# Hybrid block: delta-rule and stick-breaking attention heads, then a gated FFN

A Trainium2 kernel in raw Bass, and a series of changes to it. Each change is traced through the code, then its result is given.

One weight stream runs through the whole kernel: the sync queue loads chunks into the four `raw` slots, the scalar engine copies each quarter to `w_hi`, the vector engine forms `w_lo`, and the tensor engine multiplies the pair. Each engine except sync has its own `follow(place)`, which advances its part of this work to a numbered place, and the `PLACE` table says where the attention steps are fitted between its pieces. Banks `ps[0]` to `ps[3]` take the projections, while `ps[4]` to `ps[7]` serve transposes, the block inverses, the attention scores in `ZB` and part of the output projections. Counting semaphores order all of it: `hi_ready`, `lo_ready` and `piece_used` pace the weight ring, `bank_free` and `tok_evac` release PSUM banks, and named ones pass single results between engines.

## The inputs

The reference program's inputs, by name, type and shape:

~~~text
x: float32 [1, 256, 2048]
w_in: float32 [1, 2048, 7184]
sb_out_gain: float32 [1, 128]
dn_conv_w: float32 [1, 4, 3072]
dn_a_log: float32 [1, 8]
dn_dt_bias: float32 [1, 8]
dn_out_gain: float32 [1, 128]
w_out: float32 [1, 2048, 2048]
ln_mix_pre: float32 [1, 2048]
ln_mix_post: float32 [1, 2048]
w_up: float32 [1, 2048, 11264]
ffn_conv_w: float32 [1, 3, 11264]
ffn_conv_b: float32 [1, 11264]
w_down: float32 [1, 5632, 2048]
ln_ffn_pre: float32 [1, 2048]
ln_ffn_post: float32 [1, 2048]
~~~

## The kernel

This version passes the check below. Parts that the changes do not touch are left out, as marked.

~~~python
from contextlib import ExitStack
import numpy as np
import concourse.bass as bass
from concourse import mybir
P = 128
T = 256
D = 2048
KT = D // P
DFF = 5632
FT = DFF // P
HEADS = 8
NJ = T // P
EPS = 1e-6
QSCALE = float(P) ** -0.5
GROUP = 4
CHUNK_K = 4
CHUNK = 2048
RAW = 4
PIECE = CHUNK // 4
RING = 8
AHEAD = 6
BATCHES = 2
BH = HEADS // BATCHES
FEAT_GROUPS = 10
IN_GROUPS = 14
OUT_GROUPS = 4
SKIPPED = 4 * (IN_GROUPS - FEAT_GROUPS + OUT_GROUPS)
UP_STEPS = FT // GROUP
IN_CHUNKS = IN_GROUPS * 4
OUT_CHUNKS = OUT_GROUPS * 4
UP_CHUNKS = UP_STEPS * 8
NB = D // 512
DOWN_CHUNKS = NB * FT // 4
CHUNKS = IN_CHUNKS + OUT_CHUNKS + UP_CHUNKS + DOWN_CHUNKS
BASE = 16
LEVELS = 3
NBLK = P // BASE
UNITS = BH * NJ
ALL_UNITS = HEADS * NJ
GROUP_TILE = [0, 8, 16, 4, 12, 20, 32, 36, 40, 44]
CONV_GROUPS = 6
SILU_AT = [11, 10, 10, 15, 15, 15]
CONV_AT = [(4, 6, 8, 9)] + [(1, 3, 5, 7)] * 2 + [(1, 5, 9, 13)] * 3
def token_banks(g):
    return (2 * (g % 2), 2 * (g % 2) + 1)
def down_bank(c, j):
    return (4 + 2 * c + j) % 8
PLACE = {"ba": 14, "stat": 18, "gcum": 24, "grow": 26, "gload": 28}
for _b, _l in enumerate((44, 112)):
    for _g in range(2):
        PLACE["kt", _b, _g] = _l + _g
        PLACE["kk", _b, _g] = _l + _g
# ... lines 53 to 60 left out
        PLACE["turn", _b, _g] = _l + 39 + _g
    PLACE["store", _b] = _l + 11
    PLACE["load", _b] = _l + 13
    for _i in range(4):
        PLACE["dm", BH * _b + _i] = _l - 6 + _i
    PLACE["dexp", _b] = _l - 2
    for _i in range(BASE):
        PLACE["row", _b, _i] = _l + 21 + _i
    for _i in range(2 * LEVELS):
        PLACE["x", 2 * LEVELS * _b + _i] = _l + 41 + 9 * _i // 4
        PLACE["y", 2 * LEVELS * _b + _i] = _l + 44 + 9 * _i // 4
    for _name, _n in (("z0", 57), ("s", 59), ("o0", 59), ("ks", 61), ("qs", 61), ("z1", 63), ("o1", 65), ("rs", 67)):
        PLACE[_name, _b] = _l + _n
SB_PLACE = 181
for _r in range(BATCHES):
    _s = SB_PLACE + 19 * _r
    for _i in range(BH):
        PLACE["z", BH * _r + _i] = _s + _i // 2
        PLACE["sp", BH * _r + _i] = _s + 2 + _i
        PLACE["c", BH * _r + _i] = _s + 7 + _i // 2
        PLACE["av", BH * _r + _i] = _s + 11 + _i // 2
        PLACE["ot", BH * _r + _i] = _s + 16 + _i // 2
    PLACE["ln", _r] = _s + 4
    PLACE["att", _r] = _s + 8
    PLACE["sq", _r] = _s + 12
    PLACE["norm", _r] = _s + 13
PLACE["zmix", 0] = 211
PLACE["zturn", 0] = 214
def hybrid_block_kernel(nc, x, x_tok, wts, w_ba, pre_gains, post_gains, head_gains, dn_conv, dn_gate, ffn_cw, ffn_cb,
                        out):
    f32 = mybir.dt.float32
    f32r = mybir.dt.float32r
    ALU = mybir.AluOpType
    ACT = mybir.ActivationFunctionType
    ctx = ExitStack()
    with ctx:
        def sb(name, shape, dt=f32):
            return ctx.enter_context(nc.sbuf_tensor(name, shape, dt))
        def sem(name):
            return ctx.enter_context(nc.semaphore(name))
        xfeat = sb("xfeat", [P, KT, T])
        res = xfeat[:, :, :].rearrange("p k t -> p (k t)").rearrange("p (j d) -> p j d", j=NJ)
        raw = sb("raw", [P, RAW, CHUNK])
        w_hi = sb("w_hi", [P, RING, PIECE], f32r)
        w_lo = sb("w_lo", [P, RING, PIECE], f32r)
        half = sb("half", [P, 4, T])
        ident = sb("ident", [P, P])
        ones = sb("ones", [P, P])
        gains = sb("gains", [P, 2, KT])
        ssq = sb("ssq", [P, 2, NJ, NB])
        stat = sb("stat", [P, 4, NJ])
        dcw = sb("dcw", [P, 4, 24])
        fcw = sb("fcw", [P, 3, 2 * FT])
        fcb = sb("fcb", [P, 2 * FT])
        gate = sb("gate", [P, 3, HEADS])
        mark = sb("mark", [P, 4])
        token_scale = sb("token_scale", [P, 2, T])
        halfs = [half[:, i, :] for i in range(4)]
        base = (nc.sbuf_base + 63) // 64 * 64
        xhl = nc.alloc_sbuf_tensor_at("xhl", [P, KT, 2, T], f32r, offset=base)
        down = nc.alloc_sbuf_tensor_at("down", [P, NJ, D], f32, offset=base)
        down_gain = nc.alloc_sbuf_tensor_at("down_gain", [P, D], f32, offset=base + NJ * D * 4)
        down_sq = nc.alloc_sbuf_tensor_at("down_sq", [P, 4, 512], f32, offset=base + (NJ + 1) * D * 4)
        base += KT * 2 * T * 4
        room = (nc.sbuf_usable_end - base) // 4
        arena = nc.alloc_sbuf_tensor_at("arena", [P, room], f32, offset=base)
        act = nc.alloc_sbuf_tensor_at("ffn_act", [P, FT, 2, T], f32r, offset=base)
        mix = nc.alloc_sbuf_tensor_at("mix_hl", [P, KT, 2, T], f32r, offset=base)
        used = [0]
        def cut(n):
            a = used[0]
            used[0] += n
            assert used[0] <= room, (used[0], room)
            return arena[:, a:a + n]
# ... lines 135 to 147 left out
        triu = cut(P)
        kd = cut(BH * P).rearrange("p (i n) -> p i n", n=P)
        b0 = used[0]
        xb = cut(2 * 4 * P).rearrange("p (b u n) -> p b u n", b=2, n=P)
        bb = cut(2 * 4 * P).rearrange("p (b u n) -> p b u n", b=2, n=P)
        block_l = arena[:, b0:b0 + BASE * UNITS * BASE].rearrange("p (j u i) -> p j u i", j=BASE, i=BASE)
        osb = cut(UNITS * P).rearrange("p (u n) -> p u n", n=P)
        otok = [osb, bb.rearrange("p b u n -> p (b u) n")]
        squares = xb.rearrange("p b u n -> p (b u) n")
        grow = cut(P)[0:ALL_UNITS, :]
        hgains = cut(2 * P).rearrange("p (a n) -> p a n", n=P)
        col = cut(18 * ALL_UNITS).rearrange("p (a n) -> p a n", n=ALL_UNITS)
        conv = proj[:, 52:56, :]
        vtok = arena[:, 48 * T:56 * T].rearrange("p (j d) -> p j d", j=NJ)
        ztok = dm.rearrange("p h t -> p (h t)").rearrange("p (j d) -> p j d", j=NJ)
        xsq = arena[:, a0:a0 + D]
        xdiag = arena[:, a0 + D:a0 + D + T].rearrange("p (j c) -> p j c", j=NJ)
        wba = arena[:, 48 * T:48 * T + KT * 16].rearrange("p (k n) -> p k n", n=16)
        wba_hl = nc.alloc_sbuf_tensor_at("wba_hl", [P, KT, 2, 16], f32r, offset=base + 4 * 49 * T)
        out_gain = arena[:, 48 * T:56 * T]
        mixo = arena[:, 32 * T:48 * T].rearrange("p (j d) -> p j d", j=NJ)
        out_sq = arena[:, a0:a0 + 8 * 512].rearrange("p (n c) -> p n c", c=512)
        f0 = FT * 2 * T
        hsq = arena[:, a0:a0 + NJ * D].rearrange("p (j d) -> p j d", j=NJ)
        diag = arena[:, a0 + NJ * D:a0 + NJ * D + T].rearrange("p (j c) -> p j c", j=NJ)
        fhist = arena[:, f0:f0 + 4 * (T + 2)].rearrange("p (b t) -> p b t", b=4)
# ... lines 174 to 179 left out
        def c_(name, u):
            return col[:, name, u:u + 1]
        ps = [ctx.enter_context(nc.psum_tensor(f"bank{i}", [P, 512], f32)) for i in range(8)]
# ... lines 183 to 189 left out
        T_ = dict()
        def s(name):
            if name not in T_:
                T_[name] = sem(name)
            return T_[name]
        scratch = [nc.dram_tensor(f"base_rows{b}", (P, UNITS * BASE), f32, kind="Internal").ap() for b in range(BATCHES)]
        gate_rows = nc.dram_tensor("gate_rows", (ALL_UNITS, P), f32, kind="Internal").ap()
        spb = arena[:, a0:a0 + 4 * 1024].rearrange("p (b n) -> p b n", n=1024)
        SP = [spb[:, i, 0:384] for i in range(4)]
        AT = [spb[:, i, 384:768] for i in range(4)]
        SO_TOK = [spb[:, i, 768:1024] for i in range(4)]
        ZB = [ps[4], ps[5], ps[6], ps[7]]
        def flat(v):
            return v.rearrange("p u n -> p (u n)")
        state = flat(tmat[:, 4:8, :])
        v_new = [flat(ltri[:, 0:4, :]), flat(ltri[:, 4:8, :])]
        def half_columns(v, lv, side):
            w = BASE << lv
            if len(v.shape) == 3:
                return v.rearrange("p u (a b r) -> p u a b r", b=2, r=w)[:, :, :, side, :]
            return v.rearrange("p (a b r) -> p a b r", b=2, r=w)[:, :, side, :]
        def block_n(b):
            return slice(8 * b, 8 * b + 8)
        block = ctx.enter_context(nc.Block())
        NX = 4
        @block.sync
        def _(sp):
            for q in range(NX):
                sp.dma_start(xfeat[:, 4 * q:4 * q + 4, :], x[:, 4 * q:4 * q + 4, :]).then_inc(s(f"x_in{q}"), 16)
                sp.dma_start(raw[:, q, :], wts[q, :, :]).then_inc(raw_full[q], 16)
            with sp.Fori(1, CHUNKS // RAW) as i:
                for slot in range(RAW):
                    sp.wait_ge(lo_ready, i * (4 * RAW) + 4 * (slot + 1 - RAW))
                    sp.dma_start(raw[:, slot, :], wts[bass.ds(i * RAW + slot, 1), :, :].rearrange("a p n -> p (a n)")
                                 ).then_inc(raw_full[slot], 16)
            for j in range(NJ):
                for b in range(2):
                    sp.wait_ge(s("y_ready"), 2 * j + b + 1)
                    sp.dma_start(out[:, j, b * 1024:(b + 1) * 1024], res[:, j, b * 1024:(b + 1) * 1024]
                                 ).then_inc(out_done, 16)
            sp.wait_ge(out_done, 64)
        @block.gpsimd
        def _(pool):
            n = [0]
            def step(ins):
                n[0] += 1
                ins.then_inc(s("pool_step"), 1)
                pool.wait_ge(s("pool_step"), n[0])
            pool.memset(ones[:, :], 1.0).then_inc(s("const_ready"), 1)
            step(pool.memset(ident[:, :], 0.0))
            pool.affine_select(out=ident[:, :], in_=ident[:, :], compare_op=ALU.not_equal, fill=1.0, base=0,
                               pattern=[[-1, P]], channel_multiplier=1).then_inc(s("const_ready"), 1)
            step(pool.memset(triu[:, :], 1.0))
            pool.affine_select(out=triu[:, :], in_=triu[:, :], compare_op=ALU.is_ge, fill=0.0, base=0,
                               pattern=[[1, P]], channel_multiplier=-1).then_inc(s("const_ready"), 1)
            step(pool.memset(pos_block[:, :], 1.0))
            m = pos_block.rearrange("p (b i) -> p b i", i=BASE)
# ... lines 247 to 261 left out
            at = [-1]
            def follow(place):
                while at[0] < place:
                    at[0] += 1
                    g, j = divmod(at[0] - 13, 16)
                    if j < GROUP and 0 <= g < FEAT_GROUPS:
                        n_ = 4 * g + j
                        pool.wait_ge(bank_free, n_ + 5)
                        if n_ == 0:
                            pool.wait_ge(s("x_scale"), 1)
                        tile = proj[:, GROUP_TILE[g] + j, :]
                        query = 1 if 32 <= GROUP_TILE[g] < 40 else 0
                        pool.tensor_tensor(tile, tile, token_scale[:, query, :], ALU.mult).then_inc(s("scaled"), 1)
            def each(v):
                return v.rearrange("p (a c) -> p a c", a=1).to_broadcast([P, 4, P])
# ... lines 277 to 300 left out
            def z_gain(b):
                for j in range(NJ):
                    pool.wait_ge(s("tok_evac"), 4 + 2 * b + j + 1)
                    v = ztok[:, j, 512 * b:512 * b + 512].rearrange("p (a c) -> p a c", c=P)
                    pool.tensor_tensor(v, v, each(hgains[:, 1, :]), ALU.mult).then_inc(s("z_gain"), 1)
# ... lines 306 to 349 left out
            UG = (IN_CHUNKS + OUT_CHUNKS) // 4
            def up_scale(g):
                for q in range(GROUP):
                    pool.wait_ge(bank_free, g * 4 + (q + 5 - SKIPPED))
                    tile = fhist[:, q, 2:2 + T]
                    pool.tensor_tensor(tile, tile, token_scale[:, 0, :], ALU.mult).then_inc(s("up_scaled"), 1)
# ... lines 356 to 370 left out
        def _(act_e):
            def split(g, i):
                slot, quarter = (i // 4) % RAW, i % 4
                if quarter == 0:
                    act_e.wait_ge(raw_full[slot], (g + i // 16) * 16 + 16)
                act_e.wait_ge(piece_used, g * 16 + (i + 1))
                nc.scalar.activation(w_hi[:, i % RING, :], raw[:, slot, quarter * PIECE:(quarter + 1) * PIECE], ACT.Copy
                                     ).then_inc(hi_ready, 1)
            def halves(n, j, b, used):
                act_e.wait_ge(piece_used, used)
                act_e.wait_ge(bank_free, n + 1)
                nc.scalar.activation(halfs[j % 4], ps[b][:, T:2 * T], ACT.Copy).then_inc(half_ready, 1)
            def group_halves(g, j, skipped):
                halves(g * 4 + (j - skipped), j, j, g * 16 + (RING + 12 + j + 1))
# ... lines 385 to 395 left out
            def token_evac(g):
                n_ = g - FEAT_GROUPS
                for j in range(NJ):
                    if j == 0:
                        act_e.wait_ge(s("tok_mm"), n_ + 1)
                    else:
                        act_e.wait_ge(piece_used, RING + 16 * (g + 1))
                    dst, func = (vtok, ACT.Copy) if n_ < 2 else (ztok, ACT.Silu)
                    nc.scalar.activation(dst[:, j, 512 * (n_ % 2):512 * (n_ % 2) + 512], ps[token_banks(g)[j]][:, :], func,
                                         scale=stat[:, 3, j:j + 1]).then_inc(s("tok_evac"), 1)
            at = [-1]
            def follow(place):
                while at[0] < place:
                    at[0] += 1
                    p = at[0]
                    g, r = divmod(p, 16)
                    if p < 16 * IN_GROUPS:
                        split(g, AHEAD + r)
                    if (p - 13) % 16 < GROUP and 13 <= p < 16 * FEAT_GROUPS + 1:
                        group_halves((p - 13) // 16, (p - 13) % 16, 0)
                    if 1 <= g <= CONV_GROUPS:
                        if r + 1 in CONV_AT[g - 1]:
                            conv_first(g - 1, CONV_AT[g - 1].index(r + 1))
                        if r == SILU_AT[g - 1]:
                            t0 = GROUP_TILE[g - 1]
                            act_e.wait_ge(s("conv_done"), 4 * g)
                            nc.scalar.activation(proj[:, t0:t0 + 4, :], conv[:, :, :], ACT.Silu).then_inc(s("silu_done"), 1)
                    if r == 0 and g > FEAT_GROUPS:
                        token_evac(g - 1)
# ... lines 425 to 427 left out
                if c:
                    act_e.wait_ge(s("silu_done"), c)
                nc.scalar.activation(conv[:, j, :], proj[:, t, :], ACT.Copy, scale=dcw[:, 3, t:t + 1]
                                     ).then_inc(s("conv_first"), 1)
            def input_hi(q):
                act_e.wait_ge(s(f"x_in{q}"), 16)
                for k in range(4 * q, 4 * q + 4):
                    nc.scalar.activation(xhl[:, k, 0, :], xfeat[:, k, :], ACT.Copy, scale=gains[:, 0, k:k + 1]
                                         ).then_inc(s("xn_hi"), 1)
            act_e.wait_ge(s("gains_in"), 16)
            input_hi(0)
            for i in range(4):
                split(0, i)
            input_hi(1)
            split(0, 4)
            split(0, 5)
            input_hi(2)
            follow(1)
            input_hi(3)
            follow(4)
            act_e.wait_ge(s("xn_lo"), KT)
            act_e.dma_start(res, x_tok).then_inc(s("x_tok_in"), 16)
            act_e.dma_start(fcw[:, :, :], ffn_cw).then_inc(s("ffn_in"), 16)
            act_e.dma_start(fcb[:, :], ffn_cb).then_inc(s("ffn_in"), 16)
            act_e.wait_ge(s("wba_in"), 16)
            nc.scalar.activation(wba_hl[:, :, 0, :], wba[:, :, :], ACT.Copy).then_inc(s("wba_hi"), 1)
            follow(12)
            act_e.wait_ge(s("x_tok_in"), 16)
            for j in range(NJ):
                if j:
                    act_e.wait_ge(s("x_sq"), j)
                nc.scalar.activation(xsq, res[:, j, :], ACT.Square, accum_out=stat[:, 3, j:j + 1]).then_inc(s("x_sq"), 1)
            act_e.wait_ge(s("row_inv"), 1)
            nc.scalar.activation(stat[:, 3, :], stat[:, 3, :], ACT.Sqrt).then_inc(s("row_root"), 1)
            n = [0]
            def step(ins):
                n[0] += 1
                ins.then_inc(s("act_step"), 1)
                act_e.wait_ge(s("act_step"), n[0])
# ... lines 467 to 478 left out
            follow(PLACE["grow"] + 1)
            act_e.wait_ge(s("grow_sb"), 1)
            act_e.dma_start(gate_rows, grow).then_inc(s("gate_rows_in"), 16)
            follow(PLACE["gload"] + 1)
            act_e.wait_ge(s("gate_rows_in"), 16)
            act_e.dma_start(dm.rearrange("p h t -> p (h t)"),
                            gate_rows.rearrange("(a n) t -> a (n t)", a=1).to_broadcast([P, HEADS * T])
                            ).then_inc(s("dm_in"), 16)
            for b in range(BATCHES):
                h0 = BH * b
                follow(PLACE["dexp", b] - 1)
                act_e.wait_ge(s("ddiff"), h0 + BH)
                nc.scalar.activation(dm[:, h0:h0 + BH, :], dm[:, h0:h0 + BH, :], ACT.Exp).then_inc(s("dexp"), 1)
                for g in range(2):
                    follow(PLACE["kt", b, g] + 1)
# ... lines 494 to 498 left out
                        u = 4 * g + r
                        tile = ps[4 + g][:, r * P:(r + 1) * P]
                        if r % 2 == 0:
                            nc.scalar.activation(kd[:, u // 2, :], tile, ACT.Copy, scale=c_(KE, 8 * b + u))
                        ins = nc.scalar.activation(qa[:, u, :], tile, ACT.Square, accum_out=c_(KK, 8 * b + u))
                    ins.then_inc(s("kt_sb"), 1)
                follow(PLACE["qa", b, 1])
                act_e.wait_ge(s("k_norm"), b + 1)
                nc.scalar.activation(col[:, KN, block_n(b)], col[:, KN, block_n(b)], ACT.Sqrt).then_inc(s("k_root"), 1)
                follow(PLACE["store", b])
                act_e.wait_ge(s("packed"), 2 * b + 2)
                act_e.dma_start(scratch[b], packed.rearrange("p u i -> p (u i)")).then_inc(s("scratch_in"), 16)
                follow(PLACE["load", b])
                act_e.wait_ge(s("scratch_in"), 16 * (b + 1))
                for jh in range(2):
                    rows_ = slice(jh * BASE // 2, (jh + 1) * BASE // 2)
                    act_e.dma_start(block_l[:, rows_].rearrange("p j u i -> p (j u i)"),
                                    scratch[b].rearrange("(n j) (o x) -> n o j x", j=BASE, o=1)[:, :, rows_, :].rearrange(
                                        "n o j x -> n o (j x)").to_broadcast([NBLK, BASE, BASE * UNITS * BASE // 2])
                                    ).then_inc(s(f"block_in{jh}"), 16)
                for g in range(2):
                    follow(PLACE["qt", b, g] + 1)
                    act_e.wait_ge(s("qt_mm"), 2 * b + g + 1)
                    for r in range(4):
                        u = 4 * g + r
                        ins = nc.scalar.activation(tmat[:, u, :], ps[4 + g][:, r * P:(r + 1) * P], ACT.Square,
                                                   accum_out=c_(QQ, 8 * b + u))
                    ins.then_inc(s("qt_sb"), 1)
                for g in range(2):
                    follow(PLACE["vt", b, g] + 1)
                    act_e.wait_ge(s("vt_mm"), 2 * b + g + 1)
                    act_e.wait_ge(s("k_root"), b + 1)
                    for r in range(4):
# ... lines 532 to 557 left out
                act_e.wait_ge(s("s_mm"), b + 1)
                nc.scalar.activation(state, ps[5][:, :], ACT.Copy).then_inc(s("s_sb"), 1)
                follow(PLACE["o0", b] + 1)
                act_e.wait_ge(s("o0_mm"), b + 1)
# ... lines 562 to 585 left out
            def sb_ln(h):
                act_e.wait_ge(s("sb_e"), h + 1)
                nc.scalar.activation(SP[h % BH], SP[h % BH], ACT.Ln, bias=1.0).then_inc(s("ln_ready"), 1)
            def sb_att(h):
                act_e.wait_ge(s("c_mm"), h + 1)
                if h >= BH:
                    act_e.wait_ge(s("av_mm"), h - BH + 1)
                nc.scalar.activation(AT[h % BH], ZB[h % BH][:, 0:384], ACT.Exp).then_inc(s("att_exp"), 1)
            def sb_square(h):
                act_e.wait_ge(s("av_mm"), h + 1)
# ... lines 596 to 599 left out
            def sb_hi(h):
                follow(PLACE["ot", h] + 1)
                act_e.wait_ge(s("ot_mm"), h + 1)
                nc.scalar.activation(mix[:, 4 + h, 0, :], ZB[h % BH][:, T:2 * T], ACT.Copy).then_inc(s("sb_hi"), 1)
            def z_hi(b, g):
                act_e.wait_ge(s("zturn_mm"), 2 * b + g + 1)
                slot = (12 if b else 0) + 2 * g
                nc.scalar.activation(mix[:, slot:slot + 2, 0, :],
                                     ps[2 * b + g].rearrange("p (i t) -> p i t", t=T), ACT.Copy).then_inc(s("z_hi"), 1)
# ... lines 609 to 633 left out
            UG = IN_GROUPS + OUT_GROUPS
# ... lines 635 to 675 left out
            UC = IN_CHUNKS + OUT_CHUNKS
            def gelu_tile(i, q):
                act_e.wait_ge(s("fconv_step"), i * 24 + (3 * q + 3))
                act_e.wait_ge(s("prod_ready"), i * 4 + (q + 1))
                nc.scalar.activation(gelu[:, q, :], fconv[:, q % 2, :], ACT.Gelu_apprx_tanh
                                     ).then_inc(s("gelu_done"), 1)
            def act_hi(i, q):
                act_e.wait_ge(s("prod_ready"), i * 4 + (q + 5))
                nc.scalar.activation(act[:, bass.ds(i * 4 + q, 1), 0, :].rearrange("p a t -> p (a t)"),
                                     prod[:, q % 2, :], ACT.Copy).then_inc(s("act_hi"), 1)
# ... lines 686 to 695 left out
            def gate_slots(i, g):
                with_work(g, lambda q: gelu_tile(i, q))
# ... lines 698 to 701 left out
            DC = UC + UP_CHUNKS
            def down_split(n):
                split(DC // 4 + n // 16, n % 16)
# ... lines 705 to 715 left out
            for q in range(GROUP):
                for n_ in range(AHEAD + (0 if q == 0 else 3 * q + 3), AHEAD + 3 * q + 6):
                    down_split(n_)
                act_hi(UP_STEPS - 1, q)
            act_e.wait_ge(piece_used, RING + 4 * DC)
            act_e.dma_start(down_gain[:, :], post_gains[1, :, :]).then_inc(s("down_gain_in"), 16)
            act_e.wait_ge(s("row_root"), 3)
# ... lines 723 to 732 left out
        def _(dve):
            V = nc.vector
            n = [0]
            def step(ins):
                n[0] += 1
                ins.then_inc(s("dve_step"), 1)
                dve.wait_ge(s("dve_step"), n[0])
            def split(g, i):
                slot, quarter = (i // 4) % RAW, i % 4
                dve.wait_ge(hi_ready, g * 16 + (i + 1))
                V.tensor_tensor(w_lo[:, i % RING, :], raw[:, slot, quarter * PIECE:(quarter + 1) * PIECE],
                                w_hi[:, i % RING, :].bitcast(f32), ALU.subtract).then_inc(lo_ready, 1)
            def added(n_, j, b, out_):
                dve.wait_ge(half_ready, n_ + 1)
                return V.tensor_tensor(out_, ps[b][:, 0:T], halfs[j % 4], ALU.add).then_inc(bank_free, 1)
            V.memset(mark[:, 0:1], 0.0).then_inc(bank_free, 4)
            V.memset(mark[:, 1:2], 0.0).then_inc(piece_used, RING)
            at = [-1]
            def conv_tile(c, j):
                n_ = 4 * c + j
                t = GROUP_TILE[c] + j
                dve.wait_ge(s("conv_first"), n_ + 1)
                for lag in range(1, 4):
                    if lag > 1:
                        dve.wait_ge(s("conv_step"), 2 * n_ + lag - 1)
                    V.scalar_tensor_tensor(conv[:, j, lag:T], proj[:, t, 0:T - lag], dcw[:, 3 - lag, t:t + 1],
                                           conv[:, j, lag:T], ALU.mult, ALU.add
                                           ).then_inc(s("conv_done") if lag == 3 else s("conv_step"), 1)
            def follow(place):
                while at[0] < place:
                    at[0] += 1
                    p = at[0]
                    g, r = divmod(p, 16)
                    if p < 16 * IN_GROUPS:
                        split(g, AHEAD + r)
                    if (p - 13) % 16 < GROUP and 13 <= p < 16 * FEAT_GROUPS + 1:
                        g_, j = divmod(p - 13, 16)
                        added(4 * g_ + j, j, j, proj[:, GROUP_TILE[g_] + j, :])
                    if 1 <= g <= CONV_GROUPS and r in CONV_AT[g - 1]:
                        conv_tile(g - 1, CONV_AT[g - 1].index(r))
            def input_lo(q):
                for k in range(4 * q, 4 * q + 4):
                    dve.wait_ge(s("xn_hi"), k + 1)
                    V.scalar_tensor_tensor(xhl[:, k, 1, :], xfeat[:, k, :], gains[:, 0, k:k + 1],
                                           xhl[:, k, 0, :].bitcast(f32), ALU.mult, ALU.subtract).then_inc(s("xn_lo"), 1)
            input_lo(0)
            for i in range(4):
# ... lines 780 to 784 left out
            follow(1)
            input_lo(3)
            follow(6)
            dve.wait_ge(s("wba_hi"), 1)
            V.tensor_tensor(wba_hl[:, :, 1, :], wba[:, :, :], wba_hl[:, :, 0, :].bitcast(f32), ALU.subtract
                            ).then_inc(s("wba_lo"), 1)
            dve.wait_ge(s("const_ready"), 2)
            step(V.tensor_reduce(block_row, ident[:, :].rearrange("p (b i) -> p i b", i=BASE),
                                 mybir.AxisListType.X, ALU.add))
            follow(12)
            dve.wait_ge(s("x_sq"), NJ)
            step(V.tensor_scalar(stat[:, 3, :], stat[:, 3, :], 1.0 / D, EPS, ALU.mult, ALU.add))
            V.reciprocal(stat[:, 3, :], stat[:, 3, :]).then_inc(s("row_inv"), 1)
            follow(14)
            dve.wait_ge(s("row_root"), 1)
            for j in range(NJ):
                V.tensor_scalar(xdiag[:, j, :], ident[:, :], stat[:, 3, j:j + 1], None, ALU.mult).then_inc(s("x_diag"), 1)
            follow(PLACE["stat"])
            dve.wait_ge(s("x_sum"), 1)
# ... lines 804 to 814 left out
            def per_head(v):
                return v.rearrange("p (h o) -> p h o", o=1).to_broadcast([P, HEADS, NJ])
            def by_head(name):
                return col[:, name, :].rearrange("p (h j) -> p h j", j=NJ)
# ... lines 819 to 832 left out
            dve.wait_ge(s("grow_mm"), 1)
            V.tensor_copy(grow, ps[6][0:ALL_UNITS, 2 * P:3 * P]).then_inc(s("grow_sb"), 1)
            for b in range(BATCHES):
                h0 = BH * b
                for h in range(h0, h0 + BH):
                    follow(PLACE["dm", h])
                    dve.wait_ge(s("dm_in"), 16)
                    for j in range(NJ):
                        v = dm[:, h, j * P:(j + 1) * P]
# ... lines 842 to 867 left out
                for g in range(2):
                    follow(PLACE["pack", b, g])
                    dve.wait_ge(s("masked"), 2 * b + g + 1)
                    V.tensor_reduce(packed[:, 4 * g:4 * g + 4, :],
                                    tmat[:, 4 * g:4 * g + 4, :].rearrange("p u (b i) -> p u i b", i=BASE),
                                    mybir.AxisListType.X, ALU.add).then_inc(s("packed"), 1)
                eye_row = block_row.rearrange("p (a i) -> p a i", a=1).to_broadcast([P, UNITS, BASE])
                if b:
                    dve.wait_ge(s("spread"), 2 * b)
                V.tensor_copy(base_cols[:, :, 0:1], eye_row[:, :, 0:1]).then_inc(s("base_row"), 1)
                step(V.tensor_copy(terms[:, :, :], eye_row))
                for i in range(1, BASE):
                    follow(PLACE["row", b, i])
                    if i == 1:
                        dve.wait_ge(s("block_in0"), 16 * (b + 1))
                    if i == BASE // 2 + 1:
                        dve.wait_ge(s("block_in1"), 16 * (b + 1))
                    dve.wait_ge(s("base_row"), BASE * b + i)
                    step(V.tensor_tensor(terms[:, :, 0:i], block_l.rearrange("p j u i -> p i u j")[:, i, :, 0:i],
                                         base_cols[:, :, 0:i], ALU.mult))
                    V.tensor_reduce(base_cols[:, :, i:i + 1].rearrange("p u o -> p (u o)"), terms[:, :, 0:i + 1],
                                    mybir.AxisListType.X, ALU.add).then_inc(s("base_row"), 1)
                i0 = 2 * LEVELS * b
                for i in range(i0, i0 + 2 * LEVELS):
                    g = i % 2
                    follow(PLACE["y", i])
# ... lines 894 to 923 left out
            def sb_softplus(h):
                follow(PLACE["sp", h] + 3)
                dve.wait_ge(s("ln_ready"), h + 1)
                V.scalar_tensor_tensor(SP[h % BH], ZB[h % BH][:, 0:384], 0.0, SP[h % BH], ALU.max, ALU.add
                                       ).then_inc(s("sp_ready"), 1)
# ... lines 929 to 972 left out
            UG = IN_GROUPS + OUT_GROUPS
# ... lines 974 to 978 left out
            def inverse(row):
                step(V.tensor_scalar(row, row, 1.0 / D, EPS, ALU.mult, ALU.add))
                V.reciprocal(row, row).then_inc(s("row_inv"), 1)
            def residual(src, row, j, a_, b_, ready):
                v, r_ = src[:, j, a_:b_], res[:, j, a_:b_]
                V.scalar_tensor_tensor(r_, v, stat[:, row, j:j + 1], r_, ALU.mult, ALU.add).then_inc(s(ready), 1)
            def hidden(c):
                for j in range(NJ):
                    residual(mixo, 0, j, c * 512, (c + 1) * 512, "h_ready")
# ... lines 988 to 1044 left out
            UC = IN_CHUNKS + OUT_CHUNKS
# ... lines 1046 to 1089 left out
            DC = UC + UP_CHUNKS
# ... lines 1091 to 1116 left out
        def _(pe):
            M = nc.tensor.matmul
            def tile_piece(g, r, skipped):
                q, j = divmod(r, GROUP)
                pe.wait_ge(lo_ready, g * 16 + (r + 1))
                if q == 0:
                    pe.wait_ge(bank_free, g * 4 + (j + 1 - skipped))
# ... lines 1124 to 1131 left out
            def group(g):
                for r in range(16):
                    tile_piece(g, r, SKIPPED)
            def token_piece(p, hl, banks, first, last_):
                pe.wait_ge(lo_ready, p + 1)
                for j in range(NJ):
                    bank, t = ps[banks[j]], slice(j * P, (j + 1) * P)
# ... lines 1139 to 1145 left out
            at = [0]
            def follow(place):
                while at[0] < min(place, 16 * IN_GROUPS):
                    g, r = divmod(at[0], 16)
                    at[0] += 1
                    if g == 0 and r % 4 == 0:
                        pe.wait_ge(s("xn_lo"), r + 4)
                    if g < FEAT_GROUPS:
                        tile_piece(g, r, 0)
                        continue
                    if r == 0 and g < FEAT_GROUPS + 2:
                        pe.wait_ge(bank_free, 4 * FEAT_GROUPS + 2 + 2 * (g - FEAT_GROUPS))
                    elif r == 0:
                        pe.wait_ge(s("tok_evac"), 2 * (g - FEAT_GROUPS - 1))
                    token_piece(16 * g + r, xhl[:, r, :, :], token_banks(g), r == 0, r == KT - 1)
            follow(PLACE["ba"])
# ... lines 1162 to 1170 left out
            follow(PLACE["stat"])
            pe.wait_ge(s("const_ready"), 1)
            pe.wait_ge(s("x_diag"), NJ)
            M(ps[4][:, 0:T], ones[:, :], xdiag.rearrange("p j c -> p (j c)"), start=True, stop=True).then_inc(s("x_sum"), 1)
            follow(PLACE["gcum"])
            pe.wait_ge(s("const_ready"), 3)
            pe.wait_ge(s("g_col"), 1)
            M(ps[6][:, 0:16], triu[:, :], col[:, GATE, :], start=True, stop=True)
            M(ps[6][:, 16:32], ones[:, :], col[:, GATE, :], start=True, stop=True).then_inc(s("gcum_mm"), 1)
            follow(PLACE["grow"])
            pe.wait_ge(s("const_ready"), 2)
            pe.wait_ge(s("ke_arg"), 1)
            nc.tensor.transpose(ps[6][0:ALL_UNITS, 2 * P:3 * P], col[:, GCUM, :], ident[:, :]).then_inc(s("grow_mm"), 1)
            def turn(src, bank, done):
                for r in range(4):
                    last = nc.tensor.transpose(bank[:, r * P:(r + 1) * P], src(r), ident[:, :])
                last.then_inc(s(done), 1)
            def x_mm(i):
                b, r = divmod(i, 2 * LEVELS)
                lv, g = divmod(r, 2)
                follow(PLACE["x", i])
                pe.wait_ge(s("b_ready"), i + 1)
                if lv:
                    pe.wait_ge(s("t_ready"), i - 1)
                else:
                    pe.wait_ge(s("t_base"), 2 * b + g + 1)
                if i >= 2:
                    pe.wait_ge(s("x_sb"), i - 1)
                for u in range(4):
                    last = M(ps[4 + g][:, u * P:(u + 1) * P], bb[:, g, u, :], tmat[:, 4 * g + u, :],
                             start=True, stop=True)
                last.then_inc(s("x_mm"), 1)
# ... lines 1203 to 1217 left out
            def each_head(bank, lhs, rhs, done):
                for i in range(BH):
                    last = M(bank[:, i * P:(i + 1) * P], lhs(i), rhs(i), start=True, stop=True)
                last.then_inc(s(done), 1)
            for b in range(BATCHES):
                h0 = BH * b
                i0 = 2 * LEVELS * b
                def chunk(kind, u):
                    h, j = h0 + u // 2, u % 2
                    return proj[:, 8 * kind + h, j * P:(j + 1) * P]
                for g in range(2):
# ... lines 1229 to 1238 left out
                    elif g == 0:
                        pe.wait_ge(s("grow_sb"), 1)
                    for r in range(4):
                        k_ = chunk(1, 4 * g + r)
# ... lines 1243 to 1270 left out
                def part(v):
                    return lambda i: v[:, i * P:(i + 1) * P]
                follow(PLACE["z0", b])
                pe.wait_ge(s("t_ready"), i0 + 2 * LEVELS)
                each_head(ps[4], lambda i: tmatT[:, 2 * i, :], lambda i: proj[:, 16 + h0 + i, 0:P], "z0_mm")
                follow(PLACE["s", b])
# ... lines 1277 to 1290 left out
            def sb_z(h):
                follow(PLACE["z", h])
                zb = ZB[h % BH]
                if h >= BH:
                    pe.wait_ge(s("sb_lo"), h - BH + 1)
                M(zb[:, 0:T], proj[:, 40 + h, 0:P], proj[:, 32 + h, :], start=True, stop=False, skip_group_check=True)
                M(zb[:, T:T + P], proj[:, 40 + h, P:T], proj[:, 32 + h, P:T], start=False, stop=True,
                  skip_group_check=True).then_inc(s("z_mm"), 1)
            def sb_c(h):
                follow(PLACE["c", h])
                zb, sp_ = ZB[h % BH], SP[h % BH]
                pe.wait_ge(s("sp_mask"), h + 1)
                M(zb[:, 0:T], tri, sp_[:, 0:T], start=False, stop=False, skip_group_check=True)
                M(zb[:, P:T], neg1, sp_[:, T:T + P], start=False, stop=False, skip_group_check=True)
                M(zb[:, T:T + P], tri, sp_[:, T:T + P], start=False, stop=True, skip_group_check=True
                  ).then_inc(s("c_mm"), 1)
            def sb_av(h):
                follow(PLACE["av", h])
                pe.wait_ge(s("att_mask"), h + 1)
                pe.wait_ge(s("tok_evac"), 4)
                zb, at_, hs = ZB[h % BH], AT[h % BH], slice(h * P, (h + 1) * P)
                M(zb[:, 0:P], at_[:, 0:P], vtok[:, 0, hs], start=True, stop=True)
                M(zb[:, P:T], at_[:, P:T], vtok[:, 0, hs], start=True, stop=False)
                M(zb[:, P:T], at_[:, T:T + P], vtok[:, 1, hs], start=False, stop=True).then_inc(s("av_mm"), 1)
            def sb_ot(h):
                follow(PLACE["ot", h])
# ... lines 1317 to 1321 left out
            def z_turn(b, g):
                pe.wait_ge(s("z_mix"), 2 * b + g + 1)
                turn(lambda r: otok[b][:, 4 * g + r, :], ps[2 * b + g], "zturn_mm")
            follow(SB_PLACE)
            pe.wait_ge(s("scaled"), 4 * FEAT_GROUPS)
            pe.wait_ge(s("o0_sb"), BATCHES)
            pe.wait_ge(s("v1_sb"), BATCHES)
            pe.wait_ge(s("o1_sb"), BATCHES)
            pe.wait_ge(s("qs_sb"), BATCHES)
            for r in range(BATCHES):
                heads = range(BH * r, BH * r + BH)
                for h in heads:
                    sb_z(h)
                pe.wait_ge(s("tri_ready"), 2)
                for h in heads:
                    sb_c(h)
                for h in heads:
                    sb_av(h)
                if r:
                    follow(PLACE["zturn", 0])
                    pe.wait_ge(s("tok_evac"), 6)
                    for g in range(2):
                        z_turn(0, g)
                for h in heads:
                    sb_ot(h)
            follow(16 * IN_GROUPS)
            def out_piece(c, k):
                token_piece(16 * (IN_GROUPS + c) + k, mix[:, k, :, :], (2 * c, 2 * c + 1), k == 0, k == KT - 1)
            for k in range(KT):
# ... lines 1351 to 1356 left out
                if k in (6, 7):
                    if k == 6:
                        pe.wait_ge(s("tok_evac"), 8)
                    z_turn(1, k - 6)
                out_piece(0, k)
# ... lines 1362 to 1364 left out
            UC = IN_CHUNKS + OUT_CHUNKS
            UG = UC // 4
            def hidden_t(c):
                pe.wait_ge(s("h_ready"), NJ * (c + 1))
                if c >= 2:
                    pe.wait_ge(s("hn_lo"), 4 * (c - 1))
                for i in range(2):
                    if c < 2:
                        pe.wait_ge(s("m_evac"), 2 * c + 6)
                    for kk in range(2):
                        for j in range(NJ):
                            k = 4 * c + 2 * i + kk
                            last = nc.tensor.transpose(ps[4 + 2 * (c % 2) + i][:, (2 * kk + j) * P:(2 * kk + j + 1) * P],
                                                       res[:, j, k * P:(k + 1) * P], ident[:, :])
                    last.then_inc(s("ht_mm"), 1)
            hidden_t(0)
            hidden_t(1)
            for q in range(4):
                pe.wait_ge(s("hn_lo"), 4 * q + 4)
                for r in range(4 * q, 4 * q + 4):
                    tile_piece(UG, r, SKIPPED)
                if q < 2:
                    hidden_t(q + 2)
            pe.wait_ge(s("h_diag"), NJ)
            M(ps[4][:, 0:T], ones[:, :], diag.rearrange("p j c -> p (j c)"), start=True, stop=True
# ... lines 1390 to 1392 left out
            DC = UC + UP_CHUNKS
# ... lines 1394 to 1404 left out
    def by_columns(w):
        k, n = w.shape
        return w.reshape(k // (CHUNK_K * P), CHUNK_K, P, n // 512, 4, P).transpose(3, 0, 2, 4, 1, 5
                                                                                  ).reshape(-1, P, CHUNK)
    def by_rows(w):
        k, n = w.shape
        return w.reshape(k // (4 * P), 4, P, n // 512, 512).transpose(3, 0, 2, 1, 4).reshape(-1, P, CHUNK)
    width = BH * P
    sb, dn = w_in[:, :3 * HEADS * P], w_in[:, 3 * HEADS * P:]
    def cols(w, part, b):
        a = (2 * part + b) * width
        return w[:, a:a + width]
# ... lines 1417 to 1424 left out
def kernel(**inputs):
# ... lines 1426 to 1450 left out
    for name, v in arrays.items():
        v = _np.ascontiguousarray(v)
        feed[f"in_{name}"] = v
        args.append(nc.dram_tensor(f"in_{name}", v.shape, _mybir.dt.from_np(v.dtype), kind="ExternalInput").ap())
    out = nc.dram_tensor("out_y", (P, NJ, D), _mybir.dt.float32, kind="ExternalOutput").ap()
# ... lines 1456 to 1460 left out
~~~

## The check

Each version is built for the chip and then run in the instruction-level simulator with its race detector on. The run must end, and the outputs must be finite and agree with the reference within bounds. A version can fail by a data race (a PSUM bank conflict among them), a semaphore race, a deadlock, NaN or inf, wrong values, a read of memory that it has not written, or a refusal by the build. The simulator fills memory that was never written with NaN and refuses most reads of bytes that still belong to an earlier tile.

## Change 1, to the kernel above

~~~diff
--- before.py
+++ after.py
@@ -1185,6 +1185,9 @@
                 for r in range(4):
                     last = nc.tensor.transpose(bank[:, r * P:(r + 1) * P], src(r), ident[:, :])
                 last.then_inc(s(done), 1)
+            def keep_warm(n_, spare, v):
+                for _ in range(n_):
+                    M(spare, xhl[:, 1, 0, 0:P], v, start=True, stop=True, skip_group_check=True)
             def x_mm(i):
                 b, r = divmod(i, 2 * LEVELS)
                 lv, g = divmod(r, 2)
@@ -1333,6 +1336,9 @@
                 for h in heads:
                     sb_z(h)
                 pe.wait_ge(s("tri_ready"), 2)
+                follow(PLACE["c", BH * r])
+                for h in heads[0:2]:
+                    keep_warm(9, ZB[h % BH][:, 3 * P:4 * P], xhl[:, 0, 0, 0:P])
                 for h in heads:
                     sb_c(h)
                 for h in heads:
@@ -1377,6 +1383,8 @@
                             last = nc.tensor.transpose(ps[4 + 2 * (c % 2) + i][:, (2 * kk + j) * P:(2 * kk + j + 1) * P],
                                                        res[:, j, k * P:(k + 1) * P], ident[:, :])
                     last.then_inc(s("ht_mm"), 1)
+            pe.wait_ge(s("m_evac"), 1)
+            keep_warm(14, ps[0][:, :], xhl[:, 0, :, :].rearrange("p a t -> p (a t)"))
             hidden_t(0)
             hidden_t(1)
             for q in range(4):
~~~

This change adds a `keep_warm` helper of discarded `start=True` matmuls and calls it on columns 384:512 of two `ZB` banks before each round's `sb_c`, and on `ps[0]` before `hidden_t(0)`. Two things are to be checked: whether `sb_c`'s `start=False` matmuls still add to the scores `sb_z` left in those `ZB` banks, and whether `ps[0]` has been fully read once `m_evac` reaches 1.

`sb_z` leaves head 0's scores in `ZB[0]`, which is `ps[4]`: a `[P, 512]` float32 tile, one 2 KiB bank. `sb_c` adds to them with `start=False`. `keep_warm` writes columns 384:512 of that bank on all 128 partitions with `start=True`. By the Trainium skill's page on PSUM this clears the written-bits of the whole bank, so `sb_c` would overwrite the scores. That is a fault of values, met only at `sb_c`. The `ps[0]` call stands later in the tensor stream and touches another bank.

The write itself is the earlier fault. The scores are still to be read: `SP[0]` is formed from them for `sb_ln`, and `sb_softplus(0)` reads `ZB[h % BH][:, 0:384]` after vector place 186. Ahead of the write the tensor engine has waited for `tri_ready`, which asks for 2 in both rounds, and through place 187 for `lo_ready` 188, raised at vector place 181. `sb_c`'s wait on `sp_mask` comes after the `keep_warm` calls. Write and reads share bank and quadrants unordered, a collision even on disjoint columns.

Verdict: it fails with a data race.

Result: the version failed with a data race.

~~~text
PsumBankConflict: PSUM bank conflict (core 0): PE WRITE(bank4) and the earlier Activation READ(bank4) both use PSUM bank 4, partitions 0-31, and nothing orders them: the earlier instruction is Activation instruction #427 and engine PE is only synchronized with Activation instructions through #425. Two engines may not access one 2048-byte PSUM bank within the same 32-partition quadrant at the same time, reads included and whether or not their bytes overlap (here partitions 0-127 on Activation and 0-127 on PE): the bank is one single-ported RAM per partition and the hardware does not arbitrate. On trn2 the NEFF runs to completion and NRT reports TRAINIUM_NC_ERROR_TYPE_PSUM_COLLISION (NRT_EXEC_COMPLETED_WITH_ERR, code 1004), a colliding read can return corrupted data and a colliding Activation or DVE write is mostly dropped; measured for every pairing of a PE write, an Activation read or write and a DVE read or write in one block, clean across quadrants and across banks. Order the two with a semaphore wait, or put them on different banks. (neuron-cc's scheduler fences such pairs, in a pass concourse does not run; Tile serializes the accesses to each PSUM bank.)
[cut]
~~~

## Change 2, to the kernel above

This one passes the check and is taken as given; a later change starts from it.

~~~diff
--- before.py
+++ after.py
@@ -1185,6 +1185,9 @@
                 for r in range(4):
                     last = nc.tensor.transpose(bank[:, r * P:(r + 1) * P], src(r), ident[:, :])
                 last.then_inc(s(done), 1)
+            def keep_warm(n_, spare, v):
+                for _ in range(n_):
+                    M(spare, xhl[:, 1, 0, 0:P], v, start=True, stop=True, skip_group_check=True)
             def x_mm(i):
                 b, r = divmod(i, 2 * LEVELS)
                 lv, g = divmod(r, 2)
~~~

## Change 3, on top of change 2

~~~diff
--- before.py
+++ after.py
@@ -1336,6 +1336,9 @@
                 for h in heads:
                     sb_z(h)
                 pe.wait_ge(s("tri_ready"), 2)
+                follow(PLACE["c", BH * r])
+                pe.wait_ge(s("tok_evac"), 2 * r + 2)
+                keep_warm(18, ps[2 * r][:, 0:P], xhl[:, 0, 0, 0:P])
                 for h in heads:
                     sb_c(h)
                 for h in heads:
~~~

This change calls `keep_warm` once per round before `sb_c`, sending 18 discarded matmuls to `ps[2 * r][:, 0:P]` after a wait on `tok_evac`. Two things are to be checked: whether `ps[2 * r]` holds no open or unread `token_piece` sum when those matmuls write it, and whether the scalar engine can raise `tok_evac` to `2 * r + 2` without needing the `sb_c` results held behind that wait.

Round 0 makes the call after pieces 0 to 187. `token_banks` puts group 10 (places 160 to 175) in `ps[0]` and `ps[1]`, and group 11 (176 to 191) in `ps[2]` and `ps[3]`. `token_evac(10)` reads its two banks and raises `tok_evac` once for each, so at 2 the closed sum in `ps[0]` has been read. Round 1 calls after piece 206: group 12 is open in `ps[0]` and `ps[1]`, and `ps[2]` holds group 11's sum, read by count 4. `start=True` clears bits only in the bank written. Groups 12 and 13 reopen these banks with `r == 0` as their first piece, so nothing discarded is added.

Piece 187 needs `lo_ready` 188, hence `hi_ready` 188, raised by the scalar split at place 181. `token_evac(10)` stands at place 176, ahead of it in the same FIFO queue, and its `piece_used` wait is 184, that is 8 plus 176 pieces. In round 1, `sb_av(0)` has already waited for `tok_evac` 4. Neither wait needs the `sb_c` behind it.

Verdict: it passes the check.

Result: the version passed the check.

## Change 4, to the kernel above

~~~diff
--- before.py
+++ after.py
@@ -39,8 +39,8 @@
 ALL_UNITS = HEADS * NJ
 GROUP_TILE = [0, 8, 16, 4, 12, 20, 32, 36, 40, 44]
 CONV_GROUPS = 6
-SILU_AT = [11, 10, 10, 15, 15, 15]
-CONV_AT = [(4, 6, 8, 9)] + [(1, 3, 5, 7)] * 2 + [(1, 5, 9, 13)] * 3
+SILU_AT = [10, 10, 10, 15, 15, 15]
+CONV_AT = [(1, 3, 5, 7)] * 3 + [(1, 5, 9, 13)] * 3
 def token_banks(g):
     return (2 * (g % 2), 2 * (g % 2) + 1)
 def down_bank(c, j):
@@ -515,7 +515,7 @@
                     act_e.dma_start(block_l[:, rows_].rearrange("p j u i -> p (j u i)"),
                                     scratch[b].rearrange("(n j) (o x) -> n o j x", j=BASE, o=1)[:, :, rows_, :].rearrange(
                                         "n o j x -> n o (j x)").to_broadcast([NBLK, BASE, BASE * UNITS * BASE // 2])
-                                    ).then_inc(s(f"block_in{jh}"), 16)
+                                    ).then_inc(s("block_in"), 16)
                 for g in range(2):
                     follow(PLACE["qt", b, g] + 1)
                     act_e.wait_ge(s("qt_mm"), 2 * b + g + 1)
@@ -879,9 +879,9 @@
                 for i in range(1, BASE):
                     follow(PLACE["row", b, i])
                     if i == 1:
-                        dve.wait_ge(s("block_in0"), 16 * (b + 1))
+                        dve.wait_ge(s("block_in"), 32 * b + 16)
                     if i == BASE // 2 + 1:
-                        dve.wait_ge(s("block_in1"), 16 * (b + 1))
+                        dve.wait_ge(s("block_in"), 32 * (b + 1))
                     dve.wait_ge(s("base_row"), BASE * b + i)
                     step(V.tensor_tensor(terms[:, :, 0:i], block_l.rearrange("p j u i -> p i u j")[:, i, :, 0:i],
                                          base_cols[:, :, 0:i], ALU.mult))
~~~

This change moves the first group's convolution tiles and SiLU to earlier places and lets both halves of the `block_l` load raise one semaphore, `block_in`. Two things are to be checked: whether the first `conv_tile`, now at place 17, needs nothing the vector engine issues only after `follow(PLACE["stat"])`, and whether `block_in` at `32 * b + 16` means that the first half of `block_l` has landed.

`conv_tile(0, 0)` combines `proj` tile 0 at lags 1 to 3, so it needs the tile already multiplied by the per-token `token_scale`. gpsimd does that multiply in place and raises `scaled`, behind `pool.wait_ge(s("x_scale"), 1)`. The scale comes from the `x_sum` matmul, which the vector engine takes up only after `follow(PLACE["stat"])`, place 18.

With `CONV_AT[0]` at `(1, 3, 5, 7)`, `conv_first(0, 0)`, which copies the same tile, falls at scalar place 16. It stands there for the scaled tile, and `hi_ready` stays at 23. The vector split at place 17 needs 24, so `follow(PLACE["stat"])` does not return, `x_sum` is not taken, `x_scale` stays 0 and gpsimd scales nothing. The circle is closed.

`block_in` is a second fault. Two DMAs in flight raise it, and by the Trainium skill's page on DMA their engine increments can together make 16 before the first half has landed. Its first wait follows vector place 66, which is never reached.

Verdict: it deadlocks.

Result: the version deadlocked.

~~~text
DeadlockException: Deadlock detected!
simulate(): machine quiescent with 42 timeline(s) still parked — deadlock:
  core 0 I-167: parked on SemWait { wait: SyncWait { sync_type: semaphore, id: 117, ant_name: Some("x_scale"), wait_mode: sem_ge_imm, wait_value: Some(1), wait_reg: None }, receive_overhead_ns: 35 }
  core 0 I-169: parked on DeviceAcquire { device: Engine { engine: Pool, component: WAIT_STAGE }, role: OTHER, parts: DeviceParts { mask: 65535, mode: 0 } }
  core 0 I-171: parked on DeviceAcquire { device: Engine { engine: Pool, component: WAIT_STAGE }, role: OTHER, parts: DeviceParts { mask: 65535, mode: 0 } }
  core 0 I-173: parked on DeviceAcquire { device: Engine { engine: Pool, component: WAIT_STAGE }, role: OTHER, parts: DeviceParts { mask: 65535, mode: 0 } }
[cut]
~~~
